# A change to a kernel

A Trainium2 kernel in Tile. Each change is traced through the code before it is run; then its result is given, and at the end why.

## The inputs

From the reference program:

~~~python
D_MODEL = 1024
BATCH = 1
SEQ = 1024
DEPTH = 2
DEC_BATCH = 8
DEC_SEQ = 8
PAST_LEN = 256
PAGE_SIZE = 128
N_A_LAYERS = DEPTH // 2
N_B_LAYERS = DEPTH - N_A_LAYERS
SSM_GROUP = 16
N_GROUPS = D_MODEL // SSM_GROUP
SSM_STATE = 64
SSM_CHUNK = 128
DT_MIN = 1e-3
DT_MAX = 1e-1
N_HEADS = 8
HEAD_DIM = 64
V_DIM = 2 * HEAD_DIM
QK_WIDTH = N_HEADS * 2 * HEAD_DIM
V_WIDTH = N_HEADS * V_DIM
D_FF = 2816
CONV_W = 3
Q_BLOCK = 128
NORM_EPS = 1e-6
kernel_name = 'yoco_s5_diffattn_convffn_step'
~~~

The reference program's inputs, by name, type and shape:

~~~text
x_prompt: float32 [1, 1024, 1024]
x_sample: float32 [8, 8, 1024]
state_ssm_re: float32 [1, 8, 64, 64]
state_ssm_im: float32 [1, 8, 64, 64]
state_conv: float32 [2, 8, 2, 5632]
cache_k: float32 [20, 128, 8, 128]
cache_v: float32 [20, 128, 8, 128]
page_table: int32 [8, 2]
a_pre_g: float32 [1, 1024]
a_post_g: float32 [1, 1024]
ssm_lam_re: float32 [1, 64, 64]
ssm_lam_im: float32 [1, 64, 64]
ssm_log_dt: float32 [1, 64]
ssm_b_re: float32 [1, 64, 64, 16]
ssm_b_im: float32 [1, 64, 64, 16]
ssm_c_re: float32 [1, 64, 16, 64]
ssm_c_im: float32 [1, 64, 16, 64]
ssm_d: float32 [1, 1024]
glu_w: float32 [1, 1024, 2048]
kv_norm_g: float32 [1024]
w_k: float32 [1024, 1024]
w_v: float32 [1024, 1024]
b_pre_g: float32 [1, 1024]
b_post_g: float32 [1, 1024]
w_q: float32 [1, 1024, 1024]
lam_q1: float32 [1, 64]
lam_k1: float32 [1, 64]
lam_q2: float32 [1, 64]
lam_k2: float32 [1, 64]
sub_g: float32 [1, 128]
w_o: float32 [1, 1024, 1024]
f_pre_g: float32 [2, 1024]
f_post_g: float32 [2, 1024]
w_up: float32 [2, 1024, 5632]
conv_w: float32 [2, 3, 5632]
conv_b: float32 [2, 5632]
w_down: float32 [2, 2816, 1024]
~~~

## The kernel

This version passes the check below. Parts that the changes do not touch are left out, as marked.

~~~python
import math
from contextlib import ExitStack
import concourse.bass as bass
import concourse.tile as tile
from concourse import mybir
from concourse.bass import ds, ts
from concourse.masks import make_identity
from concourse._compat import with_exitstack
F32 = mybir.dt.float32
BF16 = mybir.dt.bfloat16
F32R = mybir.dt.float32r
I32 = mybir.dt.int32
AF = mybir.ActivationFunctionType
ALU = mybir.AluOpType
AX = mybir.AxisListType
PSUM = bass.MemoryType.PSUM
DRAM = bass.MemoryType.DRAM
P = 128
D = 1024
KT = D // P
SEQ = 1024
NB = 8
NQ = 8
TS = NB * NQ
T = SEQ + TS
NTT = SEQ // P
G = 64
C = 16
S = 64
L = 8
NCH = SEQ // L
NU = NCH + NB
FF = 2816
F2 = 2 * FF
NF = FF // P
NH = 8
HD = 64
VD = 128
PAST = 256
EPS = 1e-6
LAM_INIT = 0.8 - 0.6 * math.exp(-0.3 * 1)
MAGIC = 12582912.0
RSQ_MAGIC = float(0x5F3759DF - (1 << 22) - (1 << 30))
TWO_PI = 6.283185
HALF_PI = 1.5707963
NSPL = ((0, 384), (384, 384), (768, 320))
def bc(ap, axis, n):
    a = ap.unsqueeze(axis)
    shp = list(a.shape)
    shp[axis] = n
    return a.broadcast_to(shp)
def consts():
    import numpy as np
    r = np.arange(P)
    h, j, q = r // 16, (r // 8) % 2, r % 8
    rows = np.stack([8.0 * 2.0 ** -(h + 1.0), q, j == 0, j == 1], axis=1).astype(np.float32)
    sel = ((h * NQ + q)[:, None] == np.arange(NH * NQ)[None, :]).astype(np.float32)
    return {"c_rows": rows, "c_sel": sel}
@with_exitstack
def trunk_kernel(ctx, tc, I, O):
    nc = tc.nc
    V = nc.vector
    A = nc.scalar
    PE = nc.tensor
    GP = nc.gpsimd
    uid = [0]
    def nm(s):
        uid[0] += 1
        return f"{s}_{uid[0]}"
    cpool = ctx.enter_context(tc.tile_pool(name="cpool", bufs=1))
    pspool = ctx.enter_context(tc.tile_pool(name="pspool", bufs=1, space=PSUM))
    dpool = ctx.enter_context(tc.tile_pool(name="dpool", bufs=1, space=DRAM))
    xpool = ctx.enter_context(tc.tile_pool(name="xpool", bufs=1, side="right"))
    def psum(tag="mm"):
        return pspool.tile([P, 512], F32, tag=tag, name=nm(tag), bufs=5 if tag == "mm" else 3)
    def psum_t():
        return psum("tr")
    def ctile(shape, tag, dtype=F32):
        return cpool.tile(shape, dtype, tag=tag, name=tag)
# ... lines 80 to 88 left out
    x1d = dpool.tile([T, D], F32, tag="x1d", name="x1d")
    def flat(t, n=512):
        return t[:, 0:n]
    def rstd_from(pool, ss, n, parts, tag, n_mean=D, bufs=None):
        kw = {"bufs": bufs} if bufs else {}
        v = pool.tile([P, n], F32, tag=tag + "v", name=nm("rv"), **kw)
        s = pool.tile([P, n], F32, tag=tag + "s", name=nm("rs"), **kw)
        r = pool.tile([P, n], F32, tag=tag + "r", name=nm("rr"), **kw)
        p = slice(0, parts)
        V.tensor_scalar(v[p], ss, -0.5 / n_mean, -0.5 * EPS, op0=ALU.mult, op1=ALU.add)
        V.tensor_scalar(r[p].bitcast(I32), v[p].bitcast(I32), -0.5, RSQ_MAGIC, op0=ALU.mult, op1=ALU.add)
        for _ in range(3):
            if n == 1:
                V.scalar_tensor_tensor(s[p], r[p], r[p], v[p], op0=ALU.mult, op1=ALU.mult)
            else:
                V.tensor_tensor(s[p], r[p], r[p], ALU.mult)
                V.tensor_tensor(s[p], s[p], v[p], ALU.mult)
            V.scalar_tensor_tensor(r[p], s[p], 1.5, r[p], op0=ALU.add, op1=ALU.mult)
        return r
    xh = xpool.tile([P, KT, T], F32R, tag="xT_hi", name="xT_hi")
    xl = xpool.tile([P, KT, T], F32R, tag="xT_lo", name="xT_lo")
    def split_evac(hi_ap, lo_ap, ps_ap, scale=None):
        if scale is None:
            A.copy(hi_ap, ps_ap)
            V.tensor_tensor(lo_ap, ps_ap, hi_ap.bitcast(F32), ALU.subtract)
        else:
            A.mul(hi_ap, ps_ap, scale)
            V.scalar_tensor_tensor(lo_ap, ps_ap, scale, hi_ap.bitcast(F32), op0=ALU.mult, op1=ALU.subtract)
    def pexp(pool, out, x, shape, tag):
        def pt(shp, t, dtype=F32):
            return pool.tile(shp, dtype, tag=t, name=nm(t))
# ... lines 120 to 125 left out
        V.tensor_scalar(n, xc, 1.4426950408889634, MAGIC, op0=ALU.mult, op1=ALU.add)
        V.tensor_scalar(n, n, MAGIC, None, op0=ALU.subtract)
# ... lines 128 to 132 left out
        V.tensor_scalar(p2, n, 127.0, 8388608.0, op0=ALU.add, op1=ALU.mult)
        V.scalar_tensor_tensor(out, q, 1.0, p2.bitcast(F32), op0=ALU.add, op1=ALU.mult)
    def s5():
        with ExitStack() as c5:
            small = c5.enter_context(tc.tile_pool(name="s5small", bufs=1, side="right"))
            keep = c5.enter_context(tc.tile_pool(name="s5keep", bufs=1))
            def kt_(shape, tag):
                return (keep if tag in ("Dt", "Yt") else small).tile(shape, F32, tag=tag, name=tag)
            xp = I["x_prompt"][0].rearrange("(k j) d -> k j d", j=L)
            xq = I["x_sample"]
            xsd = dpool.tile([TS, D], F32, tag="xsd", name="xsd")
            def smp(w):
                gw = P // NB * C
                return xsd[:, w * gw : (w + 1) * gw].rearrange("(b j) (g c) -> g b j c", j=L, c=C)
# ... lines 147 to 160 left out
            with tc.tile_pool(name="s5prep", bufs=1, reuse_waits="tile") as pr:
                def pt(shape, tag, dtype=F32):
                    return pr.tile(shape, dtype, tag=tag, name=tag)
# ... lines 164 to 235 left out
                R = pt([G, 10, S], "R")
# ... lines 237 to 266 left out
                NT = pt([G, 4, L, 2, S], "NT")
# ... lines 268 to 286 left out
                EX = pt([G, 4, 2, S], "EX")
# ... lines 288 to 293 left out
                for j in range(L):
                    xj = pr.tile([P, D], F32, tag="xj", name=nm("xj"), bufs=4)
# ... lines 296 to 342 left out
            bp = c5.enter_context(tc.tile_pool(name="s5blk", bufs=2, reuse_waits="tile"))
            up = c5.enter_context(tc.tile_pool(name="s5unit", bufs=2, reuse_waits="tile"))
            BG = 8
            NBK = G // BG
# ... lines 347 to 349 left out
            zs2 = bp.tile([2 * 32, L, P], F32, tag="zs", name="zs2", bufs=1)
            def bt_(tag, bufs=None):
                return bp.tile([P, BG, P], F32, tag=tag, name=nm(tag), **({"bufs": bufs} if bufs else {}))
            def angles(b):
                gs = slice(b * BG, (b + 1) * BG)
                cosT, sinT = bt_("cosT", 3), bt_("sinT", 3)
                GP.tensor_tensor(sinT, bc(Ex[:, 3, gs], 2, NCH), bc(kk, 1, BG), ALU.mult)
                V.tensor_scalar(cosT, sinT, MAGIC, None, op0=ALU.add)
                A.activation(cosT, cosT, AF.Identity, bias=mmagic)
                GP.tensor_tensor(sinT, cosT, sinT, ALU.subtract)
                A.activation(cosT, sinT, AF.Abs)
                A.activation(sinT, sinT, AF.Sin, scale=sgn2pi)
                A.activation(cosT, cosT, AF.Sin, bias=halfpi, scale=-TWO_PI)
                trig[b] = (cosT, sinT)
            def block_in(b):
                chs = slice(b * P, (b + 1) * P)
                xg = bt_("xg")
                zk = bp.tile([P, L, P], F32, tag="zk", name=nm("zk"), bufs=3)
                zs = zs2[32 * (b % 2) : 32 * (b % 2) + NB]
                nc.sync.dma_start(zk, xp[:, :, chs])
                for j in range(L):
                    A.mul(v4(xg)[:, :, j], zk[:, j].rearrange("p (g c) -> p g c", c=C), rs[:, j : j + 1])
                return xg, zk, zs
            def tables(b):
                gs = slice(b * BG, (b + 1) * BG)
                def tb(w):
                    return Dt[:, w, :, gs].rearrange("p j g -> p g j").unsqueeze(3).broadcast_to([P, BG, L, C])
                def yb(w):
                    return Yt[:, w, :, gs].rearrange("p c g -> p g c").unsqueeze(2).broadcast_to([P, BG, L, C])
                gn, cl, cw = bt_("gn"), bt_("cl"), bt_("cw")
# ... lines 380 to 399 left out
            def ut(tag, w=P, bufs=2):
                return up.tile([P, 3, w], F32, tag=tag, name=nm(tag), bufs=bufs)
            units = [(b, u0, min(3, BG - u0)) for b in range(NBK) for u0 in range(0, BG, 3)]
            live = {}
            def stage_t(k):
# ... lines 405 to 407 left out
                U = ut("U", NU, 3)
# ... lines 409 to 428 left out
            def stage_s(k):
# ... lines 430 to 445 left out
                E = ut("E")
# ... lines 447 to 499 left out
            def block(b):
                blocks[b] = block_in(b)
                yield
                yield from tables(b)
# ... lines 504 to 508 left out
            LA = 2
            AT = 0
            BST = (2, 2, 2, 2, 2, 2)
# ... lines 512 to 534 left out
            fs = up.tile([G, 2, S], F32, tag="fs", name="fs", bufs=1)
            ft = up.tile([G, 2, S], F32, tag="ft", name="ft", bufs=1)
# ... lines 537 to 552 left out
            gs_ = up.tile([P, 2, 4, S], F32, tag="gs_", name="gs_", bufs=1)
            gt_ = up.tile([P, 2, 4, S], F32, tag="gt_", name="gt_", bufs=1)
            lre = bc(l4[:, 0], 1, 4)
            lim = bc(l4[:, 1], 1, 4)
            V.tensor_tensor(gs_[:, 0], pv[:, :, 0], lre, ALU.mult)
            V.tensor_tensor(gt_[:, 0], pv[:, :, 1], lim, ALU.mult)
# ... lines 559 to 564 left out
    wstack = ExitStack()
    pools = {}
    ORDER = [NTT] + list(range(NTT))
    ORDER_U = [0, 3, 1, 4, 2, 5, 6, NTT, 7]
    def open_dense():
        pools["w"] = wstack.enter_context(tc.tile_pool(name="wpool", bufs=1, reuse_waits="tile"))
        pools["ph"] = wstack.enter_context(tc.tile_pool(name="phase", bufs=1, reuse_waits="tile"))
    def close_dense():
        wstack.close()
        pools.clear()
    NWX = 11
    def wslot(name, dtype=F32):
        c = pools["wc"] = (pools.get("wc", -1) + 1) % NWX
        return pools["w"].tile([P, 1024], dtype, tag=f"wx{c}", name=nm(name), bufs=1)
    def load_w(parts, gains=None):
        wp = pools["w"]
        raw = wp.tile([P, 1024], F32, tag="raw", name=nm("raw"), bufs=2)
        hi, lo = wslot("whi", F32R), wslot("wlo", F32R)
        for view, src in parts:
# ... lines 584 to 591 left out
    NACC, NGR = 14, 5
    def slot(tag, shape=None, dtype=F32):
        al = {"gx": "acc", "post": "acc", "junk": "gr"}
        shp, bufs = {"acc": ([P, 2 + SEQ + NB * 10], NACC), "gx": ([P, 4, 2 * P], NACC), "gr": ([P, 512], NGR),
                     "xr": ([P, D], 2), "junk": ([P, D], NGR), "post": ([P, D], NACC),
                     "cvo": ([P, 4, 18], 2), "cpar": ([P, 2 * NF, 20], 1), "ss": ([P, 1], 4)}[tag]
        tag = al.get(tag, tag)
        return pools["ph"].tile(shape or shp, dtype, tag=tag, name=nm(tag), bufs=bufs)
    def mm3(out, lh, ll, rh, rl, start, stop, skip=False):
        kw = {"skip_group_check": True} if skip else {}
        PE.matmul(out, lh, rh, start=start, stop=False, **kw)
        PE.matmul(out, lh, rl, start=False, stop=False, **kw)
        PE.matmul(out, ll, rh, start=False, stop=stop, **kw)
    def tokens(tt):
        return (tt * P, P) if tt < NTT else (SEQ, TS)
    def row_bcast(src):
        t = slot("post")
        nc.sync.dma_start(t, src.partition_broadcast(P))
        return t
    def col_gain(src, tag):
        t = pools["ph"].tile([P, KT], F32, tag=tag, name=tag, bufs=1)
        nc.sync.dma_start(t, src.rearrange("(kt p) -> p kt", p=P))
        return t
    def square_sum(y, n):
        junk = slot("junk", dtype=BF16)
        ss = slot("ss")
        A.activation(junk[0:n], y, AF.Square, accum_out=ss[0:n])
        return ss[0:n]
    def rms_rstd(t, n):
        return rstd_from(pools["ph"], square_sum(t, n), 1, n, "n1", bufs=4)
    def tail_a(y, tt, post, xsrc, xdst, last=False):
        t0, n = tokens(tt)
        xr = slot("xr")
        nc.sync.dma_start(xr[0:n], xsrc(tt))
        halves = (slice(512, D), slice(0, 512)) if last else (slice(0, D),)
        ss = square_sum(y, n)
        for hs in halves:
            (V if last else GP).tensor_tensor(y[:, hs], y[:, hs], post[0:n, hs], ALU.mult)
        r = rstd_from(pools["ph"], ss, 1, n, "n1", bufs=4)
        for hs in halves:
            V.scalar_tensor_tensor(y[:, hs], y[:, hs], r[0:n], xr[0:n, hs], op0=ALU.mult, op1=ALU.add)
            nc.sync.dma_start(xdst(tt)[:, hs], y[:, hs])
    def tail_n(y, tt):
        n = tokens(tt)[1]
        r = rms_rstd(y, n)
        A.mul(y, y, r[0:n])
    def transposed(y, n):
        ps = psum_t()
        for c in range(4):
            PE.transpose(ps[:, c * n : (c + 1) * n], y[:, c * P : (c + 1) * P], ident[0:n, 0:n])
        return ps[:, 0 : 4 * n].rearrange("p (c t) -> p c t", c=4)
    def tail_b(y, tt, scale=None):
        t0, n = tokens(tt)
        for h in range(2):
            split_evac(xh[:, 4 * h : 4 * h + 4, t0 : t0 + n], xl[:, 4 * h : 4 * h + 4, t0 : t0 + n],
                       transposed(y[:, 512 * h : 512 * h + 512], n), scale)
    HT = 384
    class Combos:
        def __init__(self):
            self.tiles = [slot("acc", [P, 3, HT], F32R) for _ in range(8)]
        def view(self, s, part, kt, n=1):
            t, a = divmod(4 * s + kt, 3)
            return self.tiles[4 * part + t][:, a : a + n]
        def rhs(self, s, kt):
            return [self.view(s, part, kt)[:, 0] for part in range(2)]
        def store(self, s, t, c0):
            k = 0
            while k < 4:
                n = min(3 - (4 * s + k) % 3, 4 - k)
                hi, lo = [self.view(s, part, k, n)[:, :, c0 : c0 + P] for part in range(2)]
                split_evac(hi, lo, t[:, k : k + n])
                k += n
        def pair(self, ya, yb, tt):
            t0 = tt * P
            tr = lambda y: transposed(y, P)
            t1, t2, t3, t4 = [slot("gr") for _ in range(4)]
            a, b = slice(0, 512), slice(512, D)
            V.tensor_tensor(t1, yb[:, a], ya[:, a], ALU.subtract)
            GP.tensor_tensor(t3, yb[:, b], yb[:, a], ALU.subtract)
            GP.tensor_tensor(t2, yb[:, b], t1, ALU.subtract)
            V.tensor_tensor(t4, ya[:, b], t2, ALU.subtract)
            split_evac(xh[:, 0:4, t0 : t0 + P], xl[:, 0:4, t0 : t0 + P], tr(t1))
            split_evac(xh[:, 4:8, t0 : t0 + P], xl[:, 4:8, t0 : t0 + P], tr(yb[:, b]))
            for s, t in enumerate((t2, t3, t4)):
                self.store(s, tr(t), t0 - HT)
    class Tail:
        def __init__(self):
            self.n, self.q, self.combos = [], [], None
        def add(self, y, tt, *a):
            tail_a(y, tt, *a)
            self.norm()
            self.n.append((y, tt))
            if len(self.q) > 2:
                self.pop()
        def norm(self):
            for a in self.n:
                tail_n(*a)
            self.q += self.n
            self.n = []
        def pop(self):
            if self.q:
                y, tt = self.q.pop(0)
                if self.combos and HT <= tt * P < 2 * HT:
                    self.combos.pair(self.first, y, tt)
                else:
                    tail_b(y, tt)
                    self.first = y
    tail = Tail()
    def x_in(tt):
        t0, n = tokens(tt)
        return I["x_prompt"][0, t0 : t0 + n] if tt < NTT else I["x_sample"].rearrange("b q d -> (b q) d")
    def x_out(tt):
        t0, n = tokens(tt)
        return O["y_prompt"][0, t0 : t0 + n] if tt < NTT else O["y_sample"].rearrange("b q d -> (b q) d")
    def x_scr(buf):
        def f(tt):
            t0, n = tokens(tt)
            return buf[t0 : t0 + n]
        return f
    def sample_pair(t=None):
        t = slot("gx", [P, KT, 2 * TS], F32R) if t is None else t
        A.copy(t[:, :, 0:TS], xh[:, :, SEQ:T].bitcast(F32))
        V.tensor_copy(t[:, :, TS : 2 * TS], xl[:, :, SEQ:T].bitcast(F32))
        return t
    def tok_mm(tt, units, xsx):
        t0, n = tokens(tt)
        ps = psum()
        for kt in range(KT):
            wh, wl = (u[:, kt % 2] for u in units[kt // 2])
            if n == P:
                mm3(ps, xh[:, kt, t0 : t0 + n], xl[:, kt, t0 : t0 + n], wh, wl, kt == 0, kt == KT - 1)
            else:
                PE.matmul(ps, xsx[:, kt], wh, start=kt == 0, stop=False)
                PE.matmul(ps, xsx[:, kt], wl, start=False, stop=kt == KT - 1)
        return ps
    def half_units(wsrc, half, gains=lambda k2: None):
        wv = wsrc.rearrange("(kt p) f -> p kt f", p=P)
        u3 = lambda t: t.rearrange("p (k f) -> p k f", f=512)
        hs = slice(half * 512, half * 512 + 512)
        units = []
        for k2 in range(KT // 2):
            hi, lo = load_w([(u3, wv[:, 2 * k2 : 2 * k2 + 2, hs])], gains(k2))
            units.append((u3(hi), u3(lo)))
        return units
    def fold_sample(dst, ps, t=None):
        t = slot("gr") if t is None else t
        A.copy(t[0:TS], ps[TS : 2 * TS])
        V.tensor_tensor(dst, ps[0:TS], t[0:TS], ALU.add)
    def glu():
        wv = I["glu_w"][0].rearrange("(kt p) f -> p kt f", p=P)
        u4 = lambda t: t.rearrange("p (k s f) -> p k s f", k=2, s=2)
        u3 = lambda t: t.rearrange("p (k f) -> p k f", k=2)
        def units(q):
            us = []
            for k2 in range(KT // 2):
                hi, lo = load_w([(lambda r, s=s: u4(r)[:, :, s],
                                  wv[:, 2 * k2 : 2 * k2 + 2, s * D + q * 256 : s * D + (q + 1) * 256])
                                 for s in range(2)])
                us.append((u3(hi), u3(lo)))
            return us
        ws = units(0)
        xsx = sample_pair()
        post = row_bcast(I["a_post_g"][0])
        ao = {}
        for q in range(4):
            if q:
                ws = units(q)
            qs_ = slice(q * 256, (q + 1) * 256)
            for tt in ORDER_U:
                n = tokens(tt)[1]
                if q == 0:
                    ao[tt] = slot("acc")
                ps = tok_mm(tt, ws, xsx)
                if n < P:
                    g = slot("gr")[0:n]
                    fold_sample(g, ps)
                else:
                    g = ps
                sg = slot("gr")
                A.activation(sg[0:n, 0:256], g[:, 256:512], AF.Sigmoid)
                V.tensor_tensor(ao[tt][0:n, qs_], g[:, 0:256], sg[0:n, 0:256], ALU.mult)
                if q == 3:
                    if tt == 0:
                        tail.combos = Combos()
                    y = ao[tt][0:n, 0:D]
                    tail.add(y, tt, post, x_in, x_scr(x1d))
            if q == 0:
                conv_params(0)
        tail.norm()
    NPAR = 20
    NCV = 18
    LORD = (NTT, 0, 2, 4, 6)
    def conv_params(i):
        cpar = slot("cpar")
        pools["cpar"] = cpar
        for q in range(6):
            fq = min(8, 2 * NF - 8 * q)
            fs = slice(q * 8 * P, (q * 8 + fq) * P)
            rows = slot("xr")
            nc.sync.dma_start(rows[0:3, 0 : fq * P], I["conv_w"][i, :, fs])
            nc.sync.dma_start(rows[3:4, 0 : fq * P], I["conv_b"][i : i + 1, fs])
            nc.sync.dma_start(rows[4:NPAR, 0 : fq * P],
                                I["state_conv"][i].rearrange("b r f -> (b r) f")[:, fs])
            ps = psum_t()
            for f in range(fq):
                PE.transpose(ps[:, f * NPAR : (f + 1) * NPAR], rows[0:NPAR, f * P : (f + 1) * P],
                             ident[0:NPAR, 0:NPAR])
            V.tensor_copy(cpar[:, q * 8 : q * 8 + fq], ps[:, 0 : fq * NPAR].rearrange("p (f r) -> p f r", r=NPAR))
    def ffn_up(i, fpg, down):
        cp = pools["cpar"]
        wv = I["w_up"][i].rearrange("(kt p) f -> p kt f", p=P)
        u3 = lambda t: t.rearrange("p (k f) -> p k f", f=P)
        st, cvos = {}, {}
        cb = tail.combos
        def inputs(f):
            raws, hbs = [], []
            for s in range(2):
                raw = pools["w"].tile([P, 1024], F32, tag="raw", name=nm("raw"), bufs=2)
                rv = u3(raw)
                nc.sync.dma_start(rv, wv[:, :, s * FF + f * P : s * FF + (f + 1) * P])
                GP.tensor_tensor(rv, rv, bc(fpg, 2, P), ALU.mult)
                raws.append(rv)
            a11, a12, a21, a22 = [r[:, 4 * k : 4 * k + 4] for r in raws for k in range(2)]
            s12, s34 = u3(slot("xr")), u3(slot("xr"))
            s1, s2, s3, s4 = [t[:, 4 * k : 4 * k + 4] for t in (s12, s34) for k in range(2)]
            GP.tensor_tensor(s1, a21, a22, ALU.add)
            GP.tensor_tensor(s2, s1, a11, ALU.subtract)
            GP.tensor_tensor(s3, a11, a21, ALU.subtract)
            GP.tensor_tensor(s4, a12, s2, ALU.subtract)
            ws = []
            for r in (raws[0], s12, s34, raws[1]):
                hi, lo = u3(wslot("whi", F32R)), u3(wslot("wlo", F32R))
                split_evac(hi, lo, r)
                ws.append((hi, lo))
            for s in range(2):
                hb = slot("acc")
                hs = hb[:, 2 + SEQ :].rearrange("p (b r) -> p b r", r=10)
                GP.memset(hb[:, 0:2], 0.0)
                GP.tensor_copy(hs[:, :, 0:2], cp[:, s * NF + f, 4:NPAR].rearrange("p (b r) -> p b r", r=2))
                hbs.append(hb)
            st[f] = ws, hbs, []
        def prod(ps, w, k0, rhs, start):
            for k in range(4):
                rh, rl = rhs(k)
                mm3(ps[:, 0:HT], w[0][:, k0 + k], w[1][:, k0 + k], rh, rl, start and k == 0, k == 3, True)
        def x(k0, t0):
            return lambda k: (xh[:, k0 + k, t0 : t0 + HT], xl[:, k0 + k, t0 : t0 + HT])
        NAHEAD = 1
# ... lines 840 to 866 left out
        def rest(f, s):
            ws, hbs, _ = st[f]
            hi, lo = ws[3 * s]
            hb = hbs[s]
            n0, wd = 2 * HT, T - 2 * HT
            hs = hb[:, 2 + SEQ :].rearrange("p (b r) -> p b r", r=10)
            ps = psum()
            for kt in range(KT):
                mm3(ps[:, 0:wd], hi[:, kt], lo[:, kt], xh[:, kt, n0:T], xl[:, kt, n0:T], kt == 0, kt == KT - 1)
            wp = SEQ - n0
            A.copy(hb[:, 2 + n0 : 2 + SEQ], ps[:, 0:wp])
            A.copy(hs[:, :, 2:10], ps[:, wp:wd].rearrange("p (b q) -> p b q", q=NQ))
        def conv(f, s):
            _, hbs, hcs = st[f]
            if s == 0 and f % 2 == 0:
                cvos[f] = slot("cvo")
            cvo = cvos[f - f % 2]
            ft = s * NF + f
            hb = hbs[s]
            hs = hb[:, 2 + SEQ :].rearrange("p (b r) -> p b r", r=10)
            hc = slot("acc")[:, 0:T]
            hcv = hc[:, SEQ:T].rearrange("p (b q) -> p b q", q=NQ)
            A.activation(hc[:, 0:SEQ], hb[:, 2 : 2 + SEQ], AF.Identity, bias=cp[:, ft, 3:4],
                         scale=cp[:, ft, 2:3])
            A.activation(hcv, hs[:, :, 2:10], AF.Identity, bias=cp[:, ft, 3:4], scale=cp[:, ft, 2:3])
            for tap in (1, 0):
                wt = cp[:, ft, tap : tap + 1]
                V.scalar_tensor_tensor(hc[:, 0:SEQ], hb[:, tap : tap + SEQ], wt, hc[:, 0:SEQ],
                                       op0=ALU.mult, op1=ALU.add)
                V.scalar_tensor_tensor(hcv, hs[:, :, tap : tap + NQ], wt, hcv, op0=ALU.mult, op1=ALU.add)
            co = cvo[:, 2 * s + f % 2]
            GP.tensor_copy(co[:, 0:2], hb[:, SEQ : SEQ + 2])
            GP.tensor_copy(co[:, 2:NCV].rearrange("p (b r) -> p b r", r=2), hs[:, :, 8:10])
            if s == 0:
                A.activation(hc, hc, AF.Gelu_apprx_tanh)
            hcs.append(hc)
        def outputs(f):
            hcs = st.pop(f)[2]
            V.tensor_tensor(hcs[1], hcs[0], hcs[1], ALU.mult)
            nc.sync.dma_start(gd[f], hcs[1])
            if f % 2 == 1:
                cvo = cvos.pop(f - 1)
                ps = psum_t()
                for j in range(4):
                    PE.transpose(ps[0:NCV, j * P : (j + 1) * P], cvo[:, j], ident)
                cr = slot("gr")
                A.copy(cr[0:NCV], ps[0:NCV])
                crv = cr.rearrange("r (s f) -> r s f", s=2)
                fs = slice((f - 1) * P, (f + 1) * P)
                nc.sync.dma_start(O["conv_prompt"][i, 0].rearrange("r (s f) -> r s f", s=2)[:, :, fs], crv[0:2])
                nc.sync.dma_start(O["conv_sample"][i].rearrange("b r (s f) -> (b r) s f", s=2)[:, :, fs],
                                    crv[2:NCV])
# ... lines 919 to 937 left out
        tail.combos = None
    class Down:
        WOP = ("b11", "t1", "t2", "b21", "b22", "t3", "t4")
        AOP = {"b11": 0, "b21": 1, "t4": 2, "t1": 3, "t2": 4, "t3": 5, "b22": 6}
        def __init__(self, i):
            self.wv = I["w_down"][i].rearrange("(f p) d -> p f d", p=P)
            last = i == 0
            self.plan = [("p", 0, 2)] + [("s", f, 4) for f in (2, 6, 10, 14)] + [("p" if last else "s", 18, 4)]
            self.steps = []
            for c, (kind, f0, nf) in enumerate(self.plan):
                self.steps += [(c, tt) for tt in (ORDER if kind == "p" else LORD if c == len(self.plan) - 1 else (0, 2, 4, NTT, 6))]
            self.gx, self.ws, self.loads = {}, {}, {}
            fh, fl = [t.rearrange("p k t -> p (k t)") for t in (xh, xl)]
            self.xq = [fh[:, 1024 * j : 1024 * j + 1024] for j in range(7)]
            self.xp = [fl[:, 1024 * j : 1024 * j + 1024] for j in range(3)]
            cut = lambda t, o, n: t[:, o : o + n]
            self.pc = [cut(fl, 3072 + 896 * j, 896) for j in range(6)] + [cut(fh, 7168, 896)]
            self.first = self.pc[1], self.pc[2], self.pc[0]
            self.np, self.staged = 2, 0
        def weights(self, c):
# ... lines 958 to 965 left out
            for e in range(2):
                raw = [pools["w"].tile([P, 1024], F32, tag="raw", name=nm("raw"), bufs=2) for _ in range(2)]
# ... lines 968 to 987 left out
        def load(self, c, n=99):
            if c < len(self.plan):
                if c not in self.loads:
                    self.loads[c] = self.weights(c)
                for _ in range(n):
                    if next(self.loads[c], 0) == 0:
                        break
        def piece(self):
            self.np = (self.np + 1) % 10
            return self.pc[self.np] if self.np < 7 else slot("acc", dtype=F32R)[:, 0:896]
        def upto(self, k):
            while self.staged <= min(k, len(self.steps) - 1):
                self.stage(self.staged)
                self.staged += 1
        def stage(self, k):
            c, tt = self.steps[k]
            kind, f0, nf = self.plan[c]
            t0, n = tokens(tt)
            if kind == "p" or tt == NTT:
                if k == 1:
                    gr = self.gr0[:, P : 3 * P].rearrange("p (f t) -> p f t", f=2)
                else:
                    self.gr0 = gr = slot("xr" if k in (2, 3) else "gr")
                    gr = gr[:, 0 : nf * n].rearrange("p (f t) -> p f t", f=nf)
                if c:
                    gx = slot("gx", dtype=F32R)
                elif k < 2:
                    gx = slot("gr", [P, 2, 2 * P], F32R)
                else:
                    gx = self.first[(k + 1) % 3][:, 0 : 4 * P].rearrange("p (f t) -> p f t", f=2)
                nc.sync.dma_start(gr, gd[f0 : f0 + nf, :, t0 : t0 + n].rearrange("f p t -> p f t"))
                split_evac(gx[:, 0:nf, 0:n], gx[:, 0:nf, n : 2 * n], gr)
                self.gx[k] = gx
                return
            self.gx[k] = []
            for e in range(2):
                gr = slot("gr", [P, 2, 2 * P])
                nc.sync.dma_start(gr, gd[f0 + 2 * e : f0 + 2 * e + 2, :, t0 : t0 + 2 * P].rearrange("f p t -> p f t"))
                hi, lo = [self.piece().rearrange("p (o t) -> p o t", t=P) for _ in range(2)]
                sr = slot("gr").rearrange("p (o t) -> p o t", t=P)
                a11, a21, a12, a22 = [gr[:, f, P * h : P * h + P] for f in range(2) for h in range(2)]
                s1, s2, s3, s4 = [sr[:, o] for o in range(4)]
                GP.tensor_tensor(s1, a21, a22, ALU.add)
                GP.tensor_tensor(s2, s1, a11, ALU.subtract)
                GP.tensor_tensor(s3, a11, a21, ALU.subtract)
                GP.tensor_tensor(s4, a12, s2, ALU.subtract)
                split_evac(hi[:, 0:2], lo[:, 0:2], gr[:, :, 0:P])
# ... lines 1035 to 1037 left out
        def begin(self):
            self.load(0)
            self.upto(1)
    def ffn_down(dn, i, xsrc, xdst, norm):
        acc = {}
        post = [None]
        nch = len(dn.plan)
        def done(tt):
            n = tokens(tt)[1]
            y = acc[tt][0:n, 0:D]
            if n < P:
                u = slot("xr")
                A.copy(u[0:n], acc[tt][n : 2 * n, 0:D])
                V.tensor_tensor(y, y, u[0:n], ALU.add)
            if norm:
                tail.add(y, tt, post[0], xsrc, xdst)
            else:
                tail_a(y, tt, post[0], xsrc, xdst, tt == NTT - 1)
# ... lines 1056 to 1079 left out
        def add(tt, h, ps):
            a = acc[tt][:, h * 512 : (h + 1) * 512]
            V.tensor_tensor(a, ps, a, ALU.add)
        def sample(k, c):
            gx, ws = dn.gx.pop(k), dn.ws[c]
            def prod(ps, o, w, start):
                for e in range(2):
                    for j in range(2):
                        PE.matmul(ps, gx[:, 2 * e + o, 0 : 2 * TS], ws[e, w][j], start=start and e + j == 0,
                                  stop=e + j == 2, skip_group_check=True)
# ... lines 1090 to 1099 left out
            def prod(ps, w, start):
                for e in range(2):
                    (ah, al), (wh, wl) = gx[e], ws[e, w]
                    o = dn.AOP[w]
                    mm3(ps, ah[:, o], al[:, o], wh, wl, start and e == 0, e == 1, True)
# ... lines 1105 to 1129 left out
        def flush():
            while rest:
                g, cn = rest.pop()
                next(g)
                dn.load(cn, 1)
        def finish():
            while ends:
                done(ends.pop(0))
        for k, (c, tt) in enumerate(dn.steps):
# ... lines 1139 to 1174 left out
    def lam_column(lp):
        for t, src in ((kvgc, I["kv_norm_g"]), (bpgc, I["b_pre_g"][0])):
            g = slot("gr")
            nc.sync.dma_start(g[:, 0:KT], src.rearrange("(kt p) -> p kt", p=P))
            A.copy(t, g[:, 0:KT])
        pr_ = lp.tile([P, 2], F32, tag="lpr", name="lpr")
        for k in range(2):
            t = slot("gr")
            a, b = t[:, 0:HD], t[:, HD : 2 * HD]
            nc.sync.dma_start(a, I[f"lam_q{k + 1}"][0].partition_broadcast(P))
            nc.sync.dma_start(b, I[f"lam_k{k + 1}"][0].partition_broadcast(P))
            V.tensor_tensor(a, a, b, ALU.mult)
            V.tensor_reduce(pr_[:, k : k + 1], a, AX.X, ALU.add)
        e = lp.tile([P, 2], F32, tag="le", name="le")
        pexp(lp, e, pr_, [P, 2], "lx")
        V.tensor_tensor(nlam, e[:, 1:2], e[:, 0:1], ALU.subtract)
        V.tensor_scalar(nlam, nlam, -LAM_INIT, None, op0=ALU.add)
        g = slot("gr")
        nc.sync.dma_start(g[:, 0:1], I["sub_g"][0].rearrange("(e o) -> e o", o=1))
        V.tensor_scalar(sgc, g[:, 0:1], 1.0 - LAM_INIT, None, op0=ALU.mult)
    NK = PAST + NQ
    class Samples:
        def __init__(self, pool):
            self.pool = pool
            t = self.t = lambda shape, tag, bufs=1: pool.tile(shape, F32, tag=tag, name=nm(tag), bufs=bufs)
            cst = t([P, 4], "cst")
            GP.dma_start(cst, I["c_rows"])
            cut = lambda w, *ns: [w[:, sum(ns[:i]) : sum(ns[: i + 1])] for i in range(len(ns))]
            bs, s0, s1, self.sel, self.sq, c0 = cut(slot("acc"), NK, NK, NK, NH * NQ, VD, TS)
            c1, *obs = cut(slot("acc"), TS, *[2 * VD] * 4)
            self.sts, self.cbs = (s0, s1), (c0, c1)
            self.obs = [o.rearrange("p (g e) -> p g e", e=VD) for o in obs]
            GP.dma_start(self.sel, I["c_sel"])
            mk = s1
            GP.iota(bs, pattern=[[1, NK]], base=-PAST, channel_multiplier=0, allow_small_or_imprecise_dtypes=True)
            V.tensor_scalar(bs, bs, cst[:, 1:2], None, op0=ALU.subtract)
            V.tensor_scalar(mk, bs, 0.0, -1e32, op0=ALU.is_gt, op1=ALU.mult)
            V.scalar_tensor_tensor(bs, bs, cst[:, 0:1], mk, op0=ALU.mult, op1=ALU.add)
            rc = t([P, 1], "rc")
            V.scalar_tensor_tensor(rc, cst[:, 3:4], nlam, cst[:, 2:3], op0=ALU.mult, op1=ALU.add)
            self.bs, self.rc = bs, rc
            self.pgt = pool.tile([1, NB * 2], I32, tag="pgt", name="pgt", bufs=1)
            GP.dma_start(self.pgt, I["page_table"].rearrange("b n -> (b n)").rearrange("(o x) -> o x", o=1))
            self.kT, self.st, self.w = {}, {}, {}
# ... lines 1219 to 1233 left out
        def new_keys(self):
            ks = slot("acc")[0:TS, 0:D]
            nc.sync.dma_start(ks, kd[SEQ:T])
            self.ksT = slot("cpar", [P, NH, TS])
            ps = psum_t()
            for h in range(NH):
                PE.transpose(ps[:, h * TS : (h + 1) * TS], ks[:, h * P : (h + 1) * P], ident[0:TS, 0:TS])
            V.tensor_copy(self.ksT, ps.rearrange("p (h t) -> p h t", t=TS))
        def page(self, cache, b, n):
            t = slot("acc")
            pg = nc.sync.value_load(self.pgt[0:1, 2 * b + n : 2 * b + n + 1], min_val=0,
                                    max_val=I["cache_k"].shape[0] - 1)
            nc.sync.dma_start(t[:, 0:D], I[cache][ds(pg, 1)].rearrange("o p h e -> (o p) (h e)"))
            return t
# ... lines 1248 to 1278 left out
        def weights(self, b):
            st, cb = self.st.pop(b)
            ps = psum_t()
            for n in range(3):
                w = min(P, NK - n * P)
                PE.matmul(ps[0:w, n * TS : (n + 1) * TS], st[:, n * P : n * P + w], cb, start=True, stop=True)
            if b % 4 == 0:
                self.wt = slot("xr", [P, 4, 3, TS])
            wt = self.wt[:, b % 4]
            A.copy(wt[:, 0:2], ps[:, 0 : 2 * TS].rearrange("p (n t) -> p n t", t=TS))
            A.copy(wt[0:NQ, 2], ps[0:NQ, 2 * TS : 3 * TS])
            self.w[b] = wt
# ... lines 1291 to 1314 left out
    def kv_proj(sa):
# ... lines 1316 to 1325 left out
        def q_steps():
            for half in range(2):
                ps = psum()
                for k2 in range(KT // 2):
                    raw = pools["w"].tile([P, 1024], F32, tag="raw", name=nm("raw"), bufs=2)
# ... lines 1331 to 1378 left out
    def attention():
        with ExitStack() as ca:
            ap1 = ca.enter_context(tc.tile_pool(name="att1", bufs=1, reuse_waits="tile"))
            ap = ca.enter_context(tc.tile_pool(name="att", bufs=1, reuse_waits="tile"))
            def at(shape, tag, bufs=1, dtype=F32, pool=None):
                return (pool or ap).tile(shape, dtype, tag=tag, name=nm(tag), bufs=bufs)
            wq = I["w_q"][0].rearrange("(kt p) f -> p kt f", p=P)
            heads = {}
            QY = (1, 3, 5)
            def bias(h):
                tb = at([P, SEQ], "tb", 2, pool=ap1)
                if h == 0:
                    GP.iota(tb, pattern=[[4, SEQ]], base=-4 * (SEQ - P), channel_multiplier=-4,
                            allow_small_or_imprecise_dtypes=True)
                    GP.affine_select(tb[:, SEQ - P :], tb[:, SEQ - P :], pattern=[[-1, P]], compare_op=ALU.is_ge,
                                     fill=-1e32, base=0, channel_multiplier=1)
                else:
                    GP.tensor_scalar(tb, heads[h - 1]["tb"], 0.5, None, op0=ALU.mult)
                return tb
            def values_in(h):
                v = heads[h]["v"] = at([P, NTT, VD], f"v{h % 2}")
                (nc.sync if h else GP).dma_start(v, vd[0:SEQ, h * P : (h + 1) * P].rearrange("(n p) e -> p n e", p=P))
            def prep(h):
                hc = slice(h * P, (h + 1) * P)
                H = heads[h] = {}
# ... lines 1404 to 1447 left out
            def row_in(tt):
                t0, n = tokens(tt)
                e = D if tt == NTT else D - 2 * P
                rows[tt] = at([P, D], ("kr", "row")[tt % 2])
                nc.sync.dma_start(rows[tt][0:n, 0:e], od[t0 : t0 + n, 0:e])
            def row_T(tt):
                t = rows.pop(tt)
                if tt < NTT:
                    for h in (NH - 2, NH - 1):
                        A.copy(t[:, h * P : (h + 1) * P], heads[h]["oh"][:, tt])
                tail_b(t[0 : tokens(tt)[1]], tt, sgc)
            us = []
            def o_weights(k2):
                wv = I["w_o"][0].rearrange("(kt p) f -> p kt f", p=P)
                tags = (("qwh", "qwl"), ("kh00", "kh10"), ("kl00", "kl10"), ("qx00", "qx10"))[k2]
                raw = at([P, 2, 512], "qraw")
                hi, lo = [at([P, 2, 512], t, 1, F32R) for t in tags]
                nc.sync.dma_start(raw, wv[:, 2 * k2 : 2 * k2 + 2, 0:512])
                A.copy(hi, raw)
                (GP if k2 < OWG else V).tensor_tensor(lo, raw, hi.bitcast(F32), ALU.subtract)
                us.append((hi, lo))
            def o_half(tt, us, xsx):
                t0, n = tokens(tt)
                ps = tok_mm(tt, us, xsx)
                o = at([P, 512], "oo", 2)
                if n == P:
                    A.copy(o, ps)
                else:
                    fold_sample(o[0:n], ps, at([P, 512], "oo", 2))
                (GP if tt in OL else nc.scalar).dma_start(yod[t0 : t0 + n], o[0:n])
            def stage_a(h, i):
                H = heads[h]
# ... lines 1480 to 1482 left out
                S_ = [at([P, SEQ], f"S{j}", 4) for j in range(2)]
# ... lines 1484 to 1499 left out
            def stage_b(h, i, S_, sl, mid=None):
                H = heads[h]
# ... lines 1502 to 1535 left out
            LA = 3
            OL = (0,)
            OWG = 4
            OWN = (-3, -2, -1, 0)
            STEPS = [0, 1, 1, 2, 2, 3, 3, 4, 4, 4]
            steps = {}
            QORD = [0, 1, 2, 3, 4, 5, 6, 7]
            items = [(h, QORD[i] if h < NH - 1 else NTT - 1 - i) for h in range(NH) for i in range(NTT)]
            live = {}
            for n in range(-LA, len(items)):
# ... lines 1546 to 1572 left out
                else:
                    def mid():
                        if i == NTT - 2:
                            o_half(NTT, us, sample_pair(at([P, KT, 2 * TS], "v0", 1, F32R)))
                        else:
                            o_half(i + 2, us, None)
# ... lines 1579 to 1585 left out
    def o_proj():
        ws = half_units(I["w_o"][0], 1)
        post = row_bcast(I["b_post_g"][0])
        conv_params(1)
        xsx = sample_pair()
        for tt in ORDER_U:
            if tt == 0:
                tail.combos = Combos()
            t0, n = tokens(tt)
            y = slot("acc")
            nc.sync.dma_start(y[0:n, 0:512], yod[t0 : t0 + n])
            ps = tok_mm(tt, ws, xsx)
            if n == P:
                A.copy(y[:, 512:D], ps)
            else:
                fold_sample(y[0:n, 512:D], ps)
            tail.add(y[0:n, 0:D], tt, post, x_scr(x2d), x_scr(x3d))
        tail.norm()
    dtile = lambda name, shape: dpool.tile(shape, F32, tag=name, name=name)
    x2d = dtile("x2d", [T, D])
    gd = dtile("gd", [NF, P, T])
    x3d = dtile("x3d", [T, D])
    kd = dtile("kd", [T, D])
    vd = dtile("vd", [T, D])
    od = dtile("od", [T, D])
    yod = dtile("yod", [T, 512])
    kvgc = ctile([P, KT], "kvg")
    bpgc = ctile([P, KT], "bpg")
    nlam = ctile([P, 1], "nlam")
    sgc = ctile([P, 1], "sgc")
    s5()
    open_dense()
    lam_column(cpool)
    glu()
    down = Down(0)
    ffn_up(0, col_gain(I["f_pre_g"][0], "fg"), down)
    ffn_down(down, 0, x_scr(x1d), x_scr(x2d), True)
    with tc.tile_pool(name="satt", bufs=1, reuse_waits="tile") as sp:
        kv_proj(Samples(sp))
    close_dense()
    attention()
    open_dense()
    o_proj()
    down = Down(1)
    ffn_up(1, col_gain(I["f_pre_g"][1], "fg"), down)
    ffn_down(down, 1, x_scr(x3d), x_out, False)
    close_dense()
_INS = ["x_prompt", "x_sample", "state_ssm_re", "state_ssm_im", "state_conv", "cache_k", "cache_v", "page_table",
        "a_pre_g", "a_post_g", "ssm_lam_re", "ssm_lam_im", "ssm_log_dt", "ssm_b_re", "ssm_b_im", "ssm_c_re",
        "ssm_c_im", "ssm_d", "glu_w", "kv_norm_g", "w_k", "w_v", "b_pre_g", "b_post_g", "w_q", "lam_q1", "lam_k1",
        "lam_q2", "lam_k2", "sub_g", "w_o", "f_pre_g", "f_post_g", "w_up", "conv_w", "conv_b", "w_down"]
_OUTS = [("y_prompt", (1, SEQ, D)), ("y_sample", (NB, NQ, D)), ("ssm_re_prompt", (1, 1, G, S)),
         ("ssm_im_prompt", (1, 1, G, S)), ("conv_prompt", (2, 1, 2, F2)), ("k_prompt", (1, SEQ, NH, VD)),
         ("v_prompt", (1, SEQ, NH, VD)), ("ssm_re_sample", (1, NB, G, S)), ("ssm_im_sample", (1, NB, G, S)),
         ("conv_sample", (2, NB, 2, F2)), ("k_sample", (NB, NQ, NH, VD)), ("v_sample", (NB, NQ, NH, VD))]
def kernel(**inputs):
    import numpy as np
# ... lines 1643 to 1645 left out
    arrays, I, O = {}, {}, {}
    for name, a in [(n, inputs[n]) for n in _INS] + list(consts().items()):
        a = np.ascontiguousarray(a)
        arrays[f"in_{name}_dram"] = a
        I[name] = nc.dram_tensor(f"in_{name}_dram", a.shape, mybir.dt.from_np(a.dtype), kind="ExternalInput").ap()
    for name, shape in _OUTS:
        O[name] = nc.dram_tensor(f"out_{name}_dram", shape, F32, kind="ExternalOutput").ap()
# ... lines 1653 to 1657 left out
~~~

## The check

Each version is built for the chip and then run in the instruction-level simulator with its race detector on. The run must end, and the outputs must be finite and agree with the reference within bounds. A version can fail by a data race, a semaphore race, a deadlock, NaN or inf, wrong values, a read of memory that it has not written, or a refusal by the build. The simulator fills memory that was never written with NaN and refuses most reads of bytes that still belong to an earlier tile. Tile gives a tile its slot at its first write; tiles of one tag take their slots in the order in which the code first writes them, while other ready work may be reordered; a deadlock over slots is found when the kernel is built.

## Change 1, to the kernel above

~~~diff
--- before.py
+++ after.py
@@ -43,7 +43,7 @@
 RSQ_MAGIC = float(0x5F3759DF - (1 << 22) - (1 << 30))
 TWO_PI = 6.283185
 HALF_PI = 1.5707963
-NSPL = ((0, 384), (384, 384), (768, 320))
+TG = SEQ + 10 * NB
 def bc(ap, axis, n):
     a = ap.unsqueeze(axis)
     shp = list(a.shape)
@@ -608,10 +608,6 @@
         t = slot("post")
         nc.sync.dma_start(t, src.partition_broadcast(P))
         return t
-    def col_gain(src, tag):
-        t = pools["ph"].tile([P, KT], F32, tag=tag, name=tag, bufs=1)
-        nc.sync.dma_start(t, src.rearrange("(kt p) -> p kt", p=P))
-        return t
     def square_sum(y, n):
         junk = slot("junk", dtype=BF16)
         ss = slot("ss")
@@ -626,15 +622,18 @@
         halves = (slice(512, D), slice(0, 512)) if last else (slice(0, D),)
         ss = square_sum(y, n)
         for hs in halves:
-            (V if last else GP).tensor_tensor(y[:, hs], y[:, hs], post[0:n, hs], ALU.mult)
+            V.tensor_tensor(y[:, hs], y[:, hs], post[0:n, hs], ALU.mult)
         r = rstd_from(pools["ph"], ss, 1, n, "n1", bufs=4)
         for hs in halves:
             V.scalar_tensor_tensor(y[:, hs], y[:, hs], r[0:n], xr[0:n, hs], op0=ALU.mult, op1=ALU.add)
             nc.sync.dma_start(xdst(tt)[:, hs], y[:, hs])
-    def tail_n(y, tt):
+    def tail_n(y, tt, gain=None):
         n = tokens(tt)[1]
         r = rms_rstd(y, n)
-        A.mul(y, y, r[0:n])
+        if gain is None:
+            A.mul(y, y, r[0:n])
+        else:
+            V.scalar_tensor_tensor(y, y, r[0:n], gain[0:n], op0=ALU.mult, op1=ALU.mult)
     def transposed(y, n):
         ps = psum_t()
         for c in range(4):
@@ -667,8 +666,8 @@
             t1, t2, t3, t4 = [slot("gr") for _ in range(4)]
             a, b = slice(0, 512), slice(512, D)
             V.tensor_tensor(t1, yb[:, a], ya[:, a], ALU.subtract)
-            GP.tensor_tensor(t3, yb[:, b], yb[:, a], ALU.subtract)
-            GP.tensor_tensor(t2, yb[:, b], t1, ALU.subtract)
+            V.tensor_tensor(t3, yb[:, b], yb[:, a], ALU.subtract)
+            V.tensor_tensor(t2, yb[:, b], t1, ALU.subtract)
             V.tensor_tensor(t4, ya[:, b], t2, ALU.subtract)
             split_evac(xh[:, 0:4, t0 : t0 + P], xl[:, 0:4, t0 : t0 + P], tr(t1))
             split_evac(xh[:, 4:8, t0 : t0 + P], xl[:, 4:8, t0 : t0 + P], tr(yb[:, b]))
@@ -676,7 +675,7 @@
                 self.store(s, tr(t), t0 - HT)
     class Tail:
         def __init__(self):
-            self.n, self.q, self.combos = [], [], None
+            self.n, self.q, self.combos, self.gain = [], [], None, None
         def add(self, y, tt, *a):
             tail_a(y, tt, *a)
             self.norm()
@@ -685,7 +684,7 @@
                 self.pop()
         def norm(self):
             for a in self.n:
-                tail_n(*a)
+                tail_n(*a, self.gain)
             self.q += self.n
             self.n = []
         def pop(self):
@@ -752,6 +751,7 @@
         ws = units(0)
         xsx = sample_pair()
         post = row_bcast(I["a_post_g"][0])
+        tail.gain = row_bcast(I["f_pre_g"][0])
         ao = {}
         for q in range(4):
             if q:
@@ -797,8 +797,9 @@
                 PE.transpose(ps[:, f * NPAR : (f + 1) * NPAR], rows[0:NPAR, f * P : (f + 1) * P],
                              ident[0:NPAR, 0:NPAR])
             V.tensor_copy(cpar[:, q * 8 : q * 8 + fq], ps[:, 0 : fq * NPAR].rearrange("p (f r) -> p f r", r=NPAR))
-    def ffn_up(i, fpg, down):
+    def ffn_up(i, down):
         cp = pools["cpar"]
+        tail.gain = None
         wv = I["w_up"][i].rearrange("(kt p) f -> p kt f", p=P)
         u3 = lambda t: t.rearrange("p (k f) -> p k f", f=P)
         st, cvos = {}, {}
@@ -809,15 +810,14 @@
                 raw = pools["w"].tile([P, 1024], F32, tag="raw", name=nm("raw"), bufs=2)
                 rv = u3(raw)
                 nc.sync.dma_start(rv, wv[:, :, s * FF + f * P : s * FF + (f + 1) * P])
-                GP.tensor_tensor(rv, rv, bc(fpg, 2, P), ALU.mult)
                 raws.append(rv)
             a11, a12, a21, a22 = [r[:, 4 * k : 4 * k + 4] for r in raws for k in range(2)]
             s12, s34 = u3(slot("xr")), u3(slot("xr"))
             s1, s2, s3, s4 = [t[:, 4 * k : 4 * k + 4] for t in (s12, s34) for k in range(2)]
-            GP.tensor_tensor(s1, a21, a22, ALU.add)
-            GP.tensor_tensor(s2, s1, a11, ALU.subtract)
-            GP.tensor_tensor(s3, a11, a21, ALU.subtract)
-            GP.tensor_tensor(s4, a12, s2, ALU.subtract)
+            V.tensor_tensor(s1, a21, a22, ALU.add)
+            V.tensor_tensor(s2, s1, a11, ALU.subtract)
+            V.tensor_tensor(s3, a11, a21, ALU.subtract)
+            V.tensor_tensor(s4, a12, s2, ALU.subtract)
             ws = []
             for r in (raws[0], s12, s34, raws[1]):
                 hi, lo = u3(wslot("whi", F32R)), u3(wslot("wlo", F32R))
@@ -884,16 +884,11 @@
             ft = s * NF + f
             hb = hbs[s]
             hs = hb[:, 2 + SEQ :].rearrange("p (b r) -> p b r", r=10)
-            hc = slot("acc")[:, 0:T]
-            hcv = hc[:, SEQ:T].rearrange("p (b q) -> p b q", q=NQ)
-            A.activation(hc[:, 0:SEQ], hb[:, 2 : 2 + SEQ], AF.Identity, bias=cp[:, ft, 3:4],
-                         scale=cp[:, ft, 2:3])
-            A.activation(hcv, hs[:, :, 2:10], AF.Identity, bias=cp[:, ft, 3:4], scale=cp[:, ft, 2:3])
+            hc = slot("acc")[:, 0:TG]
+            A.activation(hc, hb[:, 2 : 2 + TG], AF.Identity, bias=cp[:, ft, 3:4], scale=cp[:, ft, 2:3])
             for tap in (1, 0):
-                wt = cp[:, ft, tap : tap + 1]
-                V.scalar_tensor_tensor(hc[:, 0:SEQ], hb[:, tap : tap + SEQ], wt, hc[:, 0:SEQ],
+                V.scalar_tensor_tensor(hc, hb[:, tap : tap + TG], cp[:, ft, tap : tap + 1], hc,
                                        op0=ALU.mult, op1=ALU.add)
-                V.scalar_tensor_tensor(hcv, hs[:, :, tap : tap + NQ], wt, hcv, op0=ALU.mult, op1=ALU.add)
             co = cvo[:, 2 * s + f % 2]
             GP.tensor_copy(co[:, 0:2], hb[:, SEQ : SEQ + 2])
             GP.tensor_copy(co[:, 2:NCV].rearrange("p (b r) -> p b r", r=2), hs[:, :, 8:10])
@@ -903,7 +898,7 @@
         def outputs(f):
             hcs = st.pop(f)[2]
             V.tensor_tensor(hcs[1], hcs[0], hcs[1], ALU.mult)
-            nc.sync.dma_start(gd[f], hcs[1])
+            nc.sync.dma_start(gd[f, :, 0:TG], hcs[1])
             if f % 2 == 1:
                 cvo = cvos.pop(f - 1)
                 ps = psum_t()
@@ -1004,19 +999,27 @@
             kind, f0, nf = self.plan[c]
             t0, n = tokens(tt)
             if kind == "p" or tt == NTT:
+                w = n if tt < NTT else 10 * NB
                 if k == 1:
-                    gr = self.gr0[:, P : 3 * P].rearrange("p (f t) -> p f t", f=2)
+                    gr = self.gr0[:, 2 * P : 4 * P].rearrange("p (f t) -> p f t", f=2)
                 else:
                     self.gr0 = gr = slot("xr" if k in (2, 3) else "gr")
-                    gr = gr[:, 0 : nf * n].rearrange("p (f t) -> p f t", f=nf)
+                    gr = gr[:, 0 : nf * w].rearrange("p (f t) -> p f t", f=nf)
                 if c:
                     gx = slot("gx", dtype=F32R)
                 elif k < 2:
                     gx = slot("gr", [P, 2, 2 * P], F32R)
                 else:
                     gx = self.first[(k + 1) % 3][:, 0 : 4 * P].rearrange("p (f t) -> p f t", f=2)
-                nc.sync.dma_start(gr, gd[f0 : f0 + nf, :, t0 : t0 + n].rearrange("f p t -> p f t"))
-                split_evac(gx[:, 0:nf, 0:n], gx[:, 0:nf, n : 2 * n], gr)
+                if tt < NTT:
+                    nc.sync.dma_start(gr, gd[f0 : f0 + nf, :, t0 : t0 + n].rearrange("f p t -> p f t"))
+                    split_evac(gx[:, 0:nf, 0:n], gx[:, 0:nf, n : 2 * n], gr)
+                else:
+                    e = TG - 2 - SEQ
+                    nc.sync.dma_start(gr[:, :, 0:e], gd[f0 : f0 + nf, :, SEQ + 2 : TG].rearrange("f p t -> p f t"))
+                    q4 = lambda a, r: a.rearrange("p f (b q) -> p f b q", q=r)
+                    split_evac(q4(gx[:, 0:nf, 0:n], NQ), q4(gx[:, 0:nf, n : 2 * n], NQ),
+                               q4(gr, 10)[:, :, :, 0:NQ])
                 self.gx[k] = gx
                 return
             self.gx[k] = []
@@ -1586,6 +1589,7 @@
     def o_proj():
         ws = half_units(I["w_o"][0], 1)
         post = row_bcast(I["b_post_g"][0])
+        tail.gain = row_bcast(I["f_pre_g"][1])
         conv_params(1)
         xsx = sample_pair()
         for tt in ORDER_U:
@@ -1603,7 +1607,7 @@
         tail.norm()
     dtile = lambda name, shape: dpool.tile(shape, F32, tag=name, name=name)
     x2d = dtile("x2d", [T, D])
-    gd = dtile("gd", [NF, P, T])
+    gd = dtile("gd", [NF, P, TG])
     x3d = dtile("x3d", [T, D])
     kd = dtile("kd", [T, D])
     vd = dtile("vd", [T, D])
@@ -1618,7 +1622,7 @@
     lam_column(cpool)
     glu()
     down = Down(0)
-    ffn_up(0, col_gain(I["f_pre_g"][0], "fg"), down)
+    ffn_up(0, down)
     ffn_down(down, 0, x_scr(x1d), x_scr(x2d), True)
     with tc.tile_pool(name="satt", bufs=1, reuse_waits="tile") as sp:
         kv_proj(Samples(sp))
@@ -1627,7 +1631,7 @@
     open_dense()
     o_proj()
     down = Down(1)
-    ffn_up(1, col_gain(I["f_pre_g"][1], "fg"), down)
+    ffn_up(1, down)
     ffn_down(down, 1, x_scr(x3d), x_out, False)
     close_dense()
 _INS = ["x_prompt", "x_sample", "state_ssm_re", "state_ssm_im", "state_conv", "cache_k", "cache_v", "page_table",
~~~

### Trace

1. Hunks in order.
 - `NSPL` is dropped and `TG = SEQ + 10 * NB` = 1104 is added.
 - `col_gain` is dropped.
 - `tail_a` puts the `post` multiply on Vector. `tail_n` takes `gain`.
 - `pair` puts t3 and t2 (tag "gr") on Vector.
 - `Tail` carries `gain`.
 - `glu` adds `tail.gain = row_bcast(I["f_pre_g"][0])`, one more tile of tag "acc" through the alias "post".
 - `ffn_up` loses `fpg` and its weight multiply. Four adds move to Vector.
 - `conv` runs over 1104 columns of `hb`/`hc`. `outputs` writes `gd[f, :, 0:TG]`.
 - `stage` changes the sample read of `gd`, the tile `gr`, and the k == 1 slice.
 - `o_proj` adds `tail.gain = row_bcast(I["f_pre_g"][1])`, again tag "acc".
 - `gd` becomes [NF, P, TG]. The calls lose one argument.

2. `NSPL` and `col_gain`: is there any printed user left? Both callers of `col_gain` become `ffn_up(0, down)` and `ffn_up(1, down)`. No printed line uses `NSPL` or `fpg`. Parts of `ffn_up` are left out and are not guessed at.

3. Is the gain algebra the same? Before, `rv` was scaled by `fpg[p, kt]`, which is feature kt*128+p. Now `y` is scaled along its 1024 columns before the transposes. The combinations t1..t4 are sums of columns of `y`, so the scaled values carry through. The weight sums s1, s2 and s4 mix weight rows of different kt, now unscaled. Each product sees W(gy) instead of (Wg)y, and the two agree. The residual is written by `nc.sync.dma_start(xdst(tt)[:, hs], y[:, hs])` before the in-place scaling, and Tile orders that write-after-read. `ffn_up` sets `tail.gain = None` only after `tail.norm()` at the end of `glu` or `o_proj`, so every row got its gain, and `ffn_down(…, True)` runs with None.

4. Convolution columns. `hb` has 2+1024+80 = 1106 columns. With tap 2 the read is [2, 1106), with tap 0 it is [0, 1104). `hc` takes 1104 of a slot of at least 1106. Are all of the columns written? Zeros cover 0:2, the products and `rest` the prompt, and `hs[:, :, 0:2]` and `hs[:, :, 2:10]` the sample rows. An output column t uses hb[t..t+2]. The sample group b starts at hb[1026+10b], so its output q sits at t = 1026+10b+q. `stage` reads from `SEQ + 2`, which matches. Columns 1024 and 1025 are finite and unused.

5. Sample staging. e = 1104-2-1024 = 78, and the view q4 keeps q < 8, so the last column read is 70+7 = 77, inside the 78 loaded. For k = 0 the tile holds 2*80 = 160 columns. The k = 1 slice is 256:512, disjoint and inside 512. For nf = 4 it is 320 ≤ 512. Nothing unwritten is read.

6. Engine moves. Vector reading two SBUF operands that start at partition 0 is legal. The 4-D split into `gx` has partition plus three dims, which fits the 4-D pattern of the ISA. In `tail_n` the gain is sliced `gain[0:n]`, matching y's n partitions.

7. "acc" slots in `glu`. NACC = 14. Live at q = 3 are `post`, gain, `xsx` and nine `ao` tiles: 12, where it was 11. `Combos` has 8 tiles, first written inside `pair`. Which trip writes them? Adds go 0,3,1,4,2,5,6,8,7 with these queues:
 - add 4 holds q = [0,3,1] and pops 0;
 - add 2 holds [3,1,4] and pops 3, giving `pair(ao0, ao3)`;
 - add 5 pops 1;
 - add 6 holds [4,2,5] and pops 4, giving `pair(ao1, ao4)`.
 The first pair frees ao0 and ao3, leaving 10 live and 4 free. The first writes run over combo tiles 0,4,1,5, then 2,6, then 3,7. The first four fit. The stores of t3 and t4 wait, holding two "tr" banks of three. The third bank serves `tail_b` of 1 and the next pair.

8. Can the waiting tiles of step 7 ever be served? All `ao` tiles already own slots from q = 0, so the squares and `junk` tiles of adds 5 and 6 run without a new "acc" slot. The pair (1,4) then computes t1..t4, which frees ao1, and its transposes free ao4. Tiles 2 and 6 start. `xsx` frees after `tok_mm(NTT)`, and pair (2,5) frees ao2 and ao5, which covers 3 and 7. `glu` gets through.

9. "acc" slots in `o_proj`. Here `y = slot("acc")` is taken anew per tile, with its first write by the `yod` load. After five adds (0,3,1,4,2) the live tiles are post, gain, xsx, y0, y3, y1, y4, y2 = 8. `pair(y0, y3)` frees y0 and y3, leaving 6. The combos add 8, making exactly 14. Their first writes precede that of y5 in code order.

10. y5 needs a slot. Can one come free? `xsx` is last read in `tok_mm(NTT, …)`. Its bank is of tag "mm" with 5 buffers, and the tiles for 5, 6 and 8 fit without evacuation, so these matmuls can run ahead. `xsx` frees and y5 gets its slot. That add pops 1, which runs only `tail_b`. y1 stays live as `self.first`, to be read by the next pair. Live: post, gain, y1, y4, y2, y5 and 8 combos = 14.

11. y6 needs a slot. Who could release one?
 - post waits for `tail_a` of the last tile, and gain for the last `tail_n`.
 - The combos are kept for `ffn_up`.
 - y2 and y5 wait for later pops.
 - y1 and y4 wait for `pair(y1, y4)`.
 
 That pair stands in `add` of tile 6, after `tail_a(y6)`. Its t1 is `slot("gr")`, and `junk = slot("junk")` in `tail_a(y6)` has the same tag "gr" and is written earlier in code order. That `junk` is written by `A.activation(junk[0:n], y, AF.Square, …)`, reading y6. So t1 waits for junk of y6, junk waits for y6, y6 waits for a slot, and the slot waits for the reads by t1 and t4. The cycle is closed.

12. Does the same count close for the kernel before the change? Without gain, the live set when y6 comes is post, y1, y4, y2, y5 and 8 combos = 13. y6 takes the fourteenth, its junk is written, and the pair frees y1 and y4. The old code fits with nothing to spare, which agrees with its passing. `NACC, NGR = 14, 5` is unchanged, so the gain row is one tile too many.

13. Weighing. Columns, values and operands in steps 3 to 6 hold. The slot cycle of step 11 rests on printed lines only, does not depend on engine timing, and is met while the kernel is built, before any run. The forecast is a deadlock over the "acc" slots in `o_proj`, at the tile of tt = 6.

Verdict before the run: it deadlocks (chance of passing: 6 in 100).

### Result

The version deadlocked.

~~~text
DeadlockException: Deadlock detected!
Tile raw_3349_18773 (needed by I-18774, InstDMACopy from kernel.py::812) is waiting for a slot of tag 'raw' of pool 'wpool' (bufs=2); all of that tag's slots are held by raw_3321_18535, raw_3322_18537.
Tile acc_3256_18228 (needed by I-18229, InstDMACopy from kernel.py::1600) is waiting for a slot of tag 'acc' of pool 'phase' (bufs=14); all of that tag's slots are held by acc_3146_17698, acc_3147_17700, acc_3162_17786, acc_3163_17787, acc_3164_17788, acc_3165_17789, acc_3166_17790, acc_3167_17791, acc_3168_17792, acc_3169_17793, acc_3191_17903, acc_3204_17965, acc_3219_18041, acc_3241_18152.
Tile xr_3296_18437 (needed by I-18438, InstDMACopy from kernel.py::621) is waiting for a slot of tag 'xr' of pool 'phase' (bufs=2); all of that tag's slots are held by xr_3258_18256, xr_3281_18361.
If the tiles on a line above must be live at the same time, raise bufs= for their tag or give some of them another tag.
  line 1657, in kernel: with tile.TileContext(nc, schedule_with_timeline_sim=True) as tc:
~~~

## Trying a fix

Step 11 found it: acc_3256 is y6, loaded by `InstDMACopy` at 1600; the fourteen holders include the gain row. That row must leave "acc". In `o_proj`, tag "xr" can lend one of its two slots; the waits on raw_3349 and xr_3296 follow from y6.

~~~diff
--- before.py
+++ after.py
@@ -605,6 +605,6 @@
     def tokens(tt):
         return (tt * P, P) if tt < NTT else (SEQ, TS)
-    def row_bcast(src):
-        t = slot("post")
+    def row_bcast(src, tag="post"):
+        t = slot(tag)
         nc.sync.dma_start(t, src.partition_broadcast(P))
         return t
@@ -1590,5 +1590,5 @@
         ws = half_units(I["w_o"][0], 1)
         post = row_bcast(I["b_post_g"][0])
-        tail.gain = row_bcast(I["f_pre_g"][1])
+        tail.gain = row_bcast(I["f_pre_g"][1], "xr")
         conv_params(1)
         xsx = sample_pair()
~~~

With the gain row in "xr", y6 is the fourteenth "acc" tile, as before the change, and no space is added. `conv_params` and `tail_a` each use one "xr" tile at a time, so the other slot serves them in turn. `ffn_up` needs both for `s12` and `s34`, but the last `tail_n` has freed the gain by then. The new columns and staging have yet to run, and remain the main risk. Chance of passing: 84 in 100.

The patched version passed the check.

The patched version passed; it was not run on a chip. The run confirms that moving the gain row to "xr" ends the deadlock, and that the new columns and staging agree with the reference. It is a cure, since the tiles that live together now fit. It gives up the second "xr" slot in `o_proj`, so `tail_a` cannot load the next `xr` ahead. The same call in `glu` still draws on "acc", and the pass shows that its row fits there. The message also names more buffers, so leaving "acc" was one way and not a must; whether a fifteenth slot fits in SBUF was not tried.

## Why change 1 failed

Tiles of one tag are first written in code order, as the statement of the check says. A tile that waits for a slot cannot be served by a release that depends on that same tile, here through the order of first writes in tag "gr". Before the change, the one slot still free let y6 in, its `junk` was written, and the pair behind it could give back y1 and y4.

On a chip. The build stops while the instructions are being ordered, so no program exists and nothing reaches a chip.

The trace in hindsight. The forecast was right, and step 11 decided it. The message's list of holders leaves out `xsx`, which confirms step 10: it had been released by then. Step 12's count of 13 before the change recounts correctly. The message places the stop in `o_proj`, so `glu` was not where the build stopped, as steps 7 and 8 argued. The values and columns of steps 3 to 5 are not settled by the failing build; the patched version keeps those lines and passed.

To carry over. When a change keeps one more long-lived tile in a shared tag, count the live tiles at each new request in every loop that uses the tag, and where no slot is free, check whether the release it needs depends on the waiting tile, through data or through the order of first writes in some tag; standing later in code order is not enough by itself, since other ready work may be reordered.
